# A change to a kernel

A Trainium2 kernel in Tile. Each change is traced through the code before it is run; then its result is given, and at the end why.

## The inputs

From the reference program:

~~~python
D_MODEL = 1024
BATCH = 1
SEQ = 512
DEPTH = 2
N_MIXERS = 2
N_LAYERS_A = (DEPTH + 1) // 2
N_LAYERS_B = DEPTH // 2
A_HEADS = 4
A_QK_DIM = D_MODEL // (2 * A_HEADS)
A_V_DIM = D_MODEL // A_HEADS
A_CHUNK = 128
A_HQ = A_HEADS * A_QK_DIM
A_HV = A_HEADS * A_V_DIM
A_IN_COLS = 2 * A_HQ + 2 * A_HV + 2 * A_HEADS
B_HEADS = 8
B_HEAD_DIM = D_MODEL // (2 * B_HEADS)
B_V_DIM = 2 * B_HEAD_DIM
B_ROT_DIM = B_HEAD_DIM // 4
ROPE_THETA = 500000.0
Q_BLOCK = 128
B_IN_COLS = 3 * D_MODEL
N_EXPERTS = 16
N_GROUPS = 4
EXPERTS_PER_GROUP = N_EXPERTS // N_GROUPS
TOP_K = 2
D_EXPERT = 512
MOE_BLOCK = 128
EPS = 1e-6
kernel_name = "hybrid_mlstm_diffattn_grouped_moe"
_drawn_inputs = setup_inputs
def setup_inputs(seed: int = 0) -> dict:
    key = jax.random.key(seed)
    ks = jax.random.split(key, 24)
    f32 = jnp.float32
    nrm = lambda k, shape, s: jax.random.normal(k, shape, f32) * s
    offs = jax.random.randint(ks[2], (BATCH, 1), 0, 4096, dtype=jnp.int32)
    positions = offs + jnp.arange(SEQ, dtype=jnp.int32)[None, :]
    f_bias = jnp.linspace(3.0, 6.0, A_HEADS, dtype=f32)[None, :] + nrm(ks[8], (N_LAYERS_A, A_HEADS), 0.1)
    i_bias = nrm(ks[9], (N_LAYERS_A, A_HEADS), 0.1)
    return {
        "x": nrm(ks[0], (BATCH, SEQ, D_MODEL), 1.0),
        "c": nrm(ks[1], (BATCH, D_MODEL), 1.0),
        "positions": positions,
        "norm1": 1.0 + nrm(ks[3], (DEPTH, D_MODEL), 0.02),
        "norm2": 1.0 + nrm(ks[4], (DEPTH, D_MODEL), 0.02),
        "w_ada": nrm(ks[5], (DEPTH, D_MODEL, 6 * D_MODEL), 0.5 * D_MODEL ** -0.5),
        "b_ada": nrm(ks[6], (DEPTH, 6 * D_MODEL), 0.02),
        "a_w_in": nrm(ks[7], (N_LAYERS_A, D_MODEL, A_IN_COLS), D_MODEL ** -0.5),
        "a_b_if": jnp.concatenate([i_bias, f_bias], axis=-1),
        "a_h_norm": 1.0 + nrm(ks[10], (N_LAYERS_A, A_HV), 0.02),
        "a_w_out": nrm(ks[11], (N_LAYERS_A, A_HV, D_MODEL), A_HV ** -0.5),
        "b_w_in": nrm(ks[12], (N_LAYERS_B, D_MODEL, B_IN_COLS), D_MODEL ** -0.5),
        "b_q_norm": 1.0 + nrm(ks[13], (N_LAYERS_B, B_HEAD_DIM), 0.02),
        "b_k_norm": 1.0 + nrm(ks[14], (N_LAYERS_B, B_HEAD_DIM), 0.02),
        "b_lam_q1": nrm(ks[15], (N_LAYERS_B, B_HEAD_DIM), 0.1),
        "b_lam_k1": nrm(ks[16], (N_LAYERS_B, B_HEAD_DIM), 0.1),
        "b_lam_q2": nrm(ks[17], (N_LAYERS_B, B_HEAD_DIM), 0.1),
        "b_lam_k2": nrm(ks[18], (N_LAYERS_B, B_HEAD_DIM), 0.1),
        "b_o_norm": 1.0 + nrm(ks[19], (N_LAYERS_B, B_V_DIM), 0.02),
        "b_w_out": nrm(ks[20], (N_LAYERS_B, D_MODEL, D_MODEL), D_MODEL ** -0.5),
        "w_router": nrm(ks[21], (D_MODEL, N_EXPERTS), D_MODEL ** -0.5),
        "router_bias": nrm(ks[22], (N_EXPERTS,), 0.01),
        "moe_w_gu": nrm(ks[23], (DEPTH, N_EXPERTS, D_MODEL, 2 * D_EXPERT), D_MODEL ** -0.5),
        "moe_w_down": nrm(jax.random.fold_in(key, 99), (DEPTH, N_EXPERTS, D_EXPERT, D_MODEL), D_EXPERT ** -0.5),
    }
def setup_inputs(seed=0):
    import zlib
    import numpy as np
    out = dict(_drawn_inputs(seed))
    spreads = {}
    factors = {'norm1': 2.78,
     'a_h_norm': 3.254,
     'b_q_norm': 8.0,
     'b_k_norm': 8.0,
     'b_lam_q1': 2.977,
     'b_lam_k1': 3.399,
     'b_lam_q2': 3.238,
     'b_lam_k2': 4.015,
     'b_o_norm': 5.079}
    for name, (base, spread) in spreads.items():
        noise = np.random.default_rng([zlib.crc32(name.encode()), seed]).standard_normal(out[name].shape)
        drawn = base * np.exp(spread * noise) if base else spread * noise
        out[name] = __import__('jax').numpy.asarray(drawn.astype(out[name].dtype))
    for name, factor in factors.items():
        out[name] = (out[name] * factor).astype(out[name].dtype)
    return out
~~~

## The kernel

This version passes the check below. Parts that the changes do not touch are left out, as marked.

~~~python
import math
from contextlib import ExitStack, nullcontext
from itertools import chain, islice
import numpy as np
import concourse.bass as bass
import concourse.tile as tile
from concourse import mybir
from concourse.bass import ds
from concourse._compat import with_exitstack
F32 = mybir.dt.float32
F32R = mybir.dt.float32r
BF16 = mybir.dt.bfloat16
# ... lines 13 to 15 left out
AX = mybir.AxisListType
PSUM = bass.MemoryType.PSUM
DRAM = bass.MemoryType.DRAM
P = 128
S = 512
D = 1024
NT = S // P
NK = D // P
# ... lines 24 to 41 left out
CS = 64
N_RAW = 4
# ... lines 44 to 52 left out
def trunk(ctx, tc, x, c, positions, norm1, norm2, w_ada, b_ada, a_w_in, a_b_if, a_h_norm, a_w_out,
# ... lines 54 to 56 left out
    V, A, T, G, SP = nc.vector, nc.scalar, nc.tensor, nc.gpsimd, nc.sync
    const = ctx.enter_context(tc.tile_pool(name="const", bufs=1))
    raws = ctx.enter_context(tc.tile_pool(name="raws", bufs=N_RAW))
    wsp = ctx.enter_context(tc.tile_pool(name="wsp", bufs=3))
    small = ctx.enter_context(tc.tile_pool(name="small", bufs=2))
    dram = ctx.enter_context(tc.tile_pool(name="dram", bufs=1, space=DRAM))
# ... lines 63 to 69 left out
    def t_tile(name):
        return ps_t.tile([P, 512], F32, tag="t", name=name)
    queue = []
    clock = [0, 0]
    def later(delay, fn):
        clock[1] += 1
        queue.append((clock[0] + delay * 1.5, clock[1], fn))
    def run_first():
        first = min(queue, key=lambda q: q[:2])
        queue.remove(first)
        first[2]()
    def step(most=2):
        clock[0] += 1
        for _ in range(most):
            if queue and min(q[0] for q in queue) <= clock[0]:
                run_first()
    def drain():
        while queue:
            clock[0] = max(clock[0], min(q[0] for q in queue))
            run_first()
    ordered = tc.keep_in_program_order
    live = {}
    def take(what, most):
        while live.get(what, 0) >= most:
            run_first()
        live[what] = live.get(what, 0) + 1
    def give(what):
        live[what] -= 1
    start = wsp.tile([P, 4, P], F32, tag="whi", name="start")
    crow, vrow, vrow2, jp = start[0:NK, 0], start[:, 1], start[0:16, 2], start[:, 3]
    SP.dma_start(crow, c.rearrange("o (r p) -> (o r) p", p=P))
    xt = []
    for t in range(NT):
        x_t = const.tile([P, D], F32, name=f"x{t}")
        SP.dma_start(x_t, x[0, t * P:(t + 1) * P, :])
        xt.append(x_t)
        if t < 3:
            SP.dma_start((vrow[0:96], vrow[96:112], vrow2)[t],
                         (b_ada, norm1, norm2)[t].rearrange("l (r p) -> (l r) p", p=P))
    def past(dst):
        G.iota(dst, pattern=[[1, P]], base=0, channel_multiplier=-1, allow_small_or_imprecise_dtypes=True)
    ident = const.tile([P, P], F32, name="ident")
    before = const.tile([P, P], BF16, name="before")
    ones_b = const.tile([P, P], BF16, name="ones_b")
    V.memset(ones_b, 1.0)
    ones_f = const.tile([P, P], F32, name="ones_f")
    V.memset(ones_f, 1.0)
    nhalf = const.tile([P, 16], F32, name="nhalf")
    V.memset(nhalf, -0.5)
    past(jp)
    V.tensor_scalar(ident, jp, 0.0, None, op0=ALU.is_equal)
    V.tensor_scalar(before, jp, 0.0, None, op0=ALU.is_gt)
    pc = t_tile("pc")
    T.transpose(pc[:, 0:NK], crow, ident[0:NK, 0:NK])
    cact = const.tile([P, NK], F32, name="cact")
    A.activation(cact, pc[:, 0:NK], AF.Silu)
    cpad = wsp.tile([P, NK, 32], F32, tag="wlo", name="cpad", bufs=N_LO)
    V.memset(cpad, 0.0)
    V.tensor_copy(cpad[:, :, 0], cact)
    pv = t_tile("pv")
    T.transpose(pv[:, 0:112], vrow[0:112, :], ident[0:112, 0:112])
    T.transpose(pv[:, 112:128], vrow2, ident[0:16, 0:16])
    vcol = const.tile([P, P], F32, name="vcol")
    V.tensor_copy(vcol, pv[:, 0:P])
    badc = vcol[:, 0:96].rearrange("p (l j k) -> p l j k", l=2, j=6)
    n1c = vcol[:, 96:112].rearrange("p (l k) -> p l k", l=2)
    n2c = vcol[:, 112:128].rearrange("p (l k) -> p l k", l=2)
    wrt = const.tile([P, NK, NE], F32, name="wrt")
    rbias = const.tile([P, NE], F32, name="rbias")
    eidx = const.tile([P, NE], F32, name="eidx")
    left = const.tile([P, EPG, EPG], F32, name="left")
    jidx = const.tile([P, 16, NE], F32, name="jidx")
    full = const.tile([1, NT, NE], F32, name="full")
    twin = const.tile([CS, P], F32, name="twin")
    hoff = const.tile([P, 1], F32, name="hoff")
    marks = const.tile([P, 2, NT, 2], F32, name="marks")
    gw = const.tile([P, 2, NT], F32, name="gw")
    awr = const.tile([P, NK, NE], F32, name="awr")
    swr = const.tile([P, NE], F32, name="swr")
    slot = const.tile([P, P], F32, name="slot")
    h2ds, yds = [], []
    for l in range(2):
        h2ds.append(dram.tile([S, D], F32, name=f"h2d{l}"))
        yds.append(dram.tile([2 * S, D], F32, name=f"yd{l}"))
    def hold(dst, kt=NK - 1):
        G.tensor_copy(dst, mod[0:dst.shape[0], 0, 0, kt:kt + 1])
    def moe_constants():
        ints = dict(allow_small_or_imprecise_dtypes=True)
        hold(wrt[:, 0, 0:1])
        hold(rbias[:, 0:1])
        SP.dma_start(wrt, w_router.rearrange("(k p) e -> p k e", p=P))
        SP.dma_start(rbias, router_bias.rearrange("(o e) -> o e", o=1).to_broadcast([P, NE]))
        G.iota(eidx, pattern=[[1, NE]], base=0, channel_multiplier=0, **ints)
        G.iota(left, pattern=[[1, EPG], [-1, EPG]], base=0, channel_multiplier=0, **ints)
        V.tensor_scalar(left, left, 0.0, None, op0=ALU.is_gt)
        G.iota(jidx, pattern=[[1, 16], [0, NE]], base=0, channel_multiplier=0, **ints)
        G.iota(full, pattern=[[P, NT], [0, NE]], base=0, channel_multiplier=0, **ints)
        V.tensor_copy(twin[:, 0:CS], ident[0:CS, 0:CS])
        V.tensor_copy(twin[:, CS:], ident[0:CS, 0:CS])
        V.memset(hoff[0:CS], 2.0 * OOB)
        V.memset(hoff[CS:], 2.0 * OOB + 1.0)
        for q in range(2):
            mq = marks[:, q].rearrange("p (k t) c -> p k t c", k=2)
            G.iota(mq[:, :, :, 0], pattern=[[1, 2], [2 * P, 2]], base=4 * P * q - OOB, channel_multiplier=2, **ints)
            G.iota(mq[:, :, :, 1], pattern=[[0, 2], [P, 2]], base=2 * P * q - OOB, channel_multiplier=1, **ints)
        G.iota(slot, pattern=[[1, P]], base=0, channel_multiplier=0, **ints)
    loads, last, act_last = [], [], []
    def load(src, a, n, name, where=None, after=None):
        pool, tag, bufs = where or (raws, "raw", N_RAW)
        raw = pool.tile([P, a, n], F32, tag=tag, name=name, bufs=bufs)
        if after is not None:
            G.tensor_copy(raw[:, 0, 0:1], after)
        with tc.issue_after(last[0].ins) if last else nullcontext():
            loads.append(SP.dma_start(raw, src))
        return raw
    def split(raw, a, n, name, on=V):
        hi = wsp.tile([P, a, n], F32R, tag="whi", name=name + "h")
        lo = wsp.tile([P, a, n], F32R, tag="wlo", name=name + "l", bufs=N_LO)
        A.activation(hi, raw, AF.Copy)
        on.tensor_tensor(lo, raw, hi.bitcast(F32), op=ALU.subtract)
        return hi, lo
    def triple(p0, p1, xh, xl, hi, lo, first, last):
        hi, lo = hi.rearrange("p o n -> p (o n)"), lo.rearrange("p o n -> p (o n)")
        order = [(ps, n, i) for i in range(3) for n, ps in enumerate((p0, p1))]
        for ps, n, i in sorted(order, key=lambda o: o[1]) if last else order:
            w = (hi, lo, hi)[i][:, n * 512:(n + 1) * 512]
            T.matmul(ps, (xh, xh, xl)[i], w, start=first and i == 0, stop=last and i == 2)
    wk = lambda w: w.rearrange("(k p) n -> p k n", p=P)
    room = [None, 2, []]
    mod = const.tile([P, 2, 6, NK], F32, name="mod")
# ... lines 200 to 231 stand in the diff
            ps = (y_tile, t_tile)[hf](f"rowada{j}{hf}")
            for ch in range(2):
                raw = load(wk(w_ada[0, ch * 512:(ch + 1) * 512, j * D + hf * 512:j * D + (hf + 1) * 512]), 4, 512,
                           f"ada0{j}{hf}{ch}", where[2 * i + ch])
                for k in range(4):
                    T.matmul(ps[k * 32:(k + 1) * 32], cpad[:, ch * 4 + k], raw[:, k], start=ch == 0, stop=ch == 1)
            row = room[0].tile([P, 512], F32, tag="acc", name=f"row0{j}{hf}", bufs=2)
            if i:
                A.activation(row, ps, AF.Copy)
            else:
                V.tensor_copy(row, ps)
            rows.append(row)
        def sums():
            ps = t_tile(f"psada0{hf}")
            for i, row in enumerate(rows[::-1]):
                for k in range(4):
                    T.matmul(ps[:, i * 4 + k:i * 4 + k + 1], row[:, k * P:(k + 1) * P], ones_f[:, 0:1], start=True,
                             stop=True)
            c4 = slice(hf * 4, hf * 4 + 4)
            V.tensor_tensor(mod[:, 0, 0:2, c4], ps[:, 0:8].rearrange("p (a k) -> p a k", a=2), badc[:, 0, 0:2, c4],
                            op=ALU.add)
        return sums
    def modulation_parts(l):
        for i, j in (((0, 2), (0, 3), (0, 4), (0, 5), (1, 0), (1, 1)), ((1, 2), (1, 3), (1, 4), (1, 5)))[l]:
            yield from ada(i, j)
    def modscale(l, j, nrm, name):
        a = small.tile([P, NK], F32, tag="modscale", name=name, bufs=4)
        V.tensor_scalar(a, mod[:, l, j], 1.0, None, op0=ALU.add)
        V.tensor_tensor(a, a, nrm, op=ALU.mult)
        return a
    def rowbcast(dst, col):
        for hf in range(2):
            ps = y_tile("psrow")
            for k in range(4):
                T.transpose(ps[:, k * P:(k + 1) * P], col[:, hf * 4 + k:hf * 4 + k + 1].to_broadcast([P, P]), ident)
            A.activation(dst[:, hf * 512:(hf + 1) * 512], ps, AF.Copy)
    def rstd_of(src, ncol, count, name, pows=[]):
        r = small.tile([P, ncol], F32, tag=f"rstd{ncol}", name=name, bufs=4)
        V.tensor_scalar(r, src, 1.0 / count, EPS, op0=ALU.mult, op1=ALU.add)
        pows.append(G.tensor_tensor(r, r, nhalf[:, 0:ncol], op=ALU.pow))
        return r
    def normed_T(l, t, pool, junk, dst, rows, bank):
        ss = small.tile([P, 1], F32, tag="ss", name=f"ss{l}{t}", bufs=4)
        A.activation(junk, xt[t], AF.Square, accum_out=ss)
        r = rstd_of(ss, 1, D, f"r{l}{t}")
        ps = [bank(f"hT{l}{t}{hf}") for hf in range(2)]
        for kt in range(NK):
            T.transpose(ps[kt // 4][:, kt % 4 * P:(kt % 4 + 1) * P], xt[t][:, kt * P:(kt + 1) * P], ident)
        row = rows[t // 2][:, t % 2 * P:(t % 2 + 1) * P]
        T.transpose(row, r.to_broadcast([P, P]), ident)
        rrow = pool.tile([P, P], F32, tag="rot", name=f"rrows{l}{t}", bufs=2)
        A.activation(rrow, row, AF.Copy)
        for hf in range(2):
            V.tensor_tensor(dst[:, hf * 4:hf * 4 + 4], ps[hf].rearrange("p (k t) -> p k t", k=4),
                            rrow[:, None, :].to_broadcast([P, 4, P]), op=ALU.mult)
# ... lines 287 to 292 left out
    def scale_of(l, k4):
        a1 = small.tile([P, 4], F32, tag="modscale", name=f"a1_{l}{k4.start}", bufs=4)
        V.tensor_scalar(a1, mod[:, l, 1, k4], 1.0, None, op0=ALU.add)
        V.tensor_tensor(a1, a1, n1c[:, l, k4], op=ALU.mult)
        return [a1[:, k:k + 1] for k in range(4)]
    def in_parts(hi, lo, x):
        A.activation(hi, x, AF.Copy)
        V.tensor_tensor(lo, x, hi.bitcast(F32), op=ALU.subtract)
    def modulated(xT, h, hf):
        a1 = scale_of(0, slice(hf * 4, hf * 4 + 4))
        for k in range(4):
            x, sh = xT[:, hf * 4 + k], mod[:, 0, 0, hf * 4 + k:hf * 4 + k + 1]
            V.tensor_scalar(x, x, a1[k], sh, op0=ALU.mult, op1=ALU.add)
            in_parts(*channels(h, hf * 4 + k), x)
    def modulated_tokens(x, h, t, a1):
        for kt in range(NK):
            sh = mod[:, 1, 0, kt:kt + 1]
            if kt % 2:
                V.tensor_scalar(x[:, kt], x[:, kt], a1[kt], sh, op0=ALU.mult, op1=ALU.add)
            else:
                A.activation(x[:, kt], x[:, kt], AF.Identity, scale=a1[kt], bias=sh)
            if kt % 4 == 3:
                in_parts(*(p[:, kt - 3:kt + 1] for p in tokens(h, t)), x[:, kt - 3:kt + 1])
    def half_to_T(row, hf, dhi, dlo, name):
        ps = t_tile(name)
        for k in range(4):
            kt = hf * 4 + k
            T.transpose(ps[:, k * P:(k + 1) * P], row[:, kt * P:(kt + 1) * P], ident)
        pv3 = ps.rearrange("p (k t) -> p k t", k=4)
        A.activation(dhi, pv3, AF.Copy)
        V.tensor_tensor(dlo, pv3, dhi.bitcast(F32), op=ALU.subtract)
    def rows_to_T(row, dhi, dlo, name):
        for hf in range(2):
            half_to_T(row, hf, *(d[:, hf * 4:hf * 4 + 4] for d in (dhi, dlo)), f"{name}{hf}")
    def strip(w, col0, name, mix, n=512, first=None):
        a = 1024 // n
        for k0 in range(0, NK, 2 * a):
            raw = load(wk(w[k0 * P:(k0 + 2 * a) * P, col0:col0 + n]), 2 * a, n, f"{name}w{k0}",
                       first and first[k0 // (2 * a)])
            for k in (0, a):
                yield k0 + k, split(raw[:, k:k + a], a, n, f"{name}s{k0 + k}", G if name in ("qk0", "b00") else V)
                next(mix, None)
    def proj_rows(at, w, col0, evac, name, mix, n=512, by_token=False):
        ps = [mm_tile(f"{name}p{t}")[:, 0:n] for t in range(NT)]
        def products(t, kt0, hi, lo):
            a = 1024 // n
            for k in range(a):
                kt = kt0 + k
                xh, xl = at(t, kt)
                T.matmul(ps[t], xh, hi[:, k], start=kt == 0, stop=False)
                T.matmul(ps[t], xh, lo[:, k], start=False, stop=False)
                T.matmul(ps[t], xl, hi[:, k], start=False, stop=kt == NK - 1)
            if kt0 + a == NK:
                evac(t, ps[t])
            step()
        if by_token:
            parts = list(strip(w, col0, name, mix, n))
            for t in range(NT):
                for kt0, (hi, lo) in parts:
                    products(t, kt0, hi, lo)
        else:
            for kt0, (hi, lo) in strip(w, col0, name, mix, n):
                for t in range(NT):
                    products(t, kt0, hi, lo)
    def proj_cols(hs, w, col0, evac, name, mix, first=None):
        ps = [mm_tile(f"{name}p{h}") for h in range(4)]
# ... lines 359 to 370 left out
    def out_proj(l, half, grow, h, turned, w_out, kept, mods, done):
        ts = (2 * half, 2 * half + 1)
        ps = {(t, n): mm_tile(f"po{l}{t}{n}") for t in ts for n in range(2)}
        parts = {}
        def products(t, kt):
            while (t, kt) not in turned:
                run_first()
            triple(ps[t, 0], ps[t, 1], *(p[:, kt] for p in tokens(h, t)), *parts[kt], kt == 0, kt == NK - 1)
            if kt == NK - 1:
                for n in range(2):
                    cols = slice(n * 512, (n + 1) * 512)
                    if half == 0:
                        V.tensor_tensor(ps[t, n], ps[t, n], grow[:, cols], op=ALU.mult)
                    V.tensor_tensor(xt[t][:, cols], xt[t][:, cols], ps[t, n], op=ALU.add)
                done(t)
            step()
        for ch in range(4):
            if half == 0:
                kept.append(load(wk(w_out[ch * 256:(ch + 1) * 256, :]), 2, D, f"wo{l}{ch}"))
            raw = kept[ch]
            for k in range(2):
                kt = ch * 2 + k
                parts[kt] = split(raw[:, k:k + 1], 1, D, f"wos{l}{half}{kt}")
                if half == 0:
                    G.tensor_tensor(raw[:, k], raw[:, k], grow, op=ALU.mult)
                if kt < NK - 3:
                    for t in ts:
                        products(t, kt)
                if k:
                    next(mods, None)
        for t in ts:
            for kt in range(NK - 3, NK):
                products(t, kt)
    def mlstm(outer, mods):
        w_in = a_w_in[0]
        h = operand(outer, [P, 4, S], "a")
        at = lambda t, kt: [x[:, t * P:(t + 1) * P] for x in channels(h, kt)]
        with ExitStack() as st:
            soon = st.enter_context(tc.tile_pool(name="soon0", bufs=1))
            pool = st.enter_context(tc.tile_pool(name="mls", bufs=1))
            room[0:2] = soon, 2
            xT = pool.tile([P, NK, S], F32, tag="xnT", name="xnT0")
            rows = [y_tile(f"rrow0{i}") for i in range(2)]
            for t in range(NT):
                normed_T(0, t, pool, pool.tile([P, D], F32, tag="xn", name=f"sq0{t}"), xT[:, :, t * P:(t + 1) * P], rows, mm_tile)
# ... lines 416 to 430 left out
            SP.dma_start(wg_raw, wk(w_in[:, 3072:3080]))
            bif = pool.tile([P, 2 * AH], F32, name="bif")
            hn = pool.tile([P, D], F32, name="hn")
            later(12, moe_constants)
# ... lines 435 to 438 left out
            def gates_split():
# ... lines 440 to 442 left out
                SP.dma_start(hn, a_h_norm[0:1, :].to_broadcast([P, D]))
                wg = pool.tile([P, NK, 4 * AH], F32R, name="wg")
                G.tensor_copy(wg[:, :, 0:8], wg_raw)
                G.tensor_tensor(wg[:, :, 8:16], wg_raw, wg[:, :, 0:8].bitcast(F32), op=ALU.subtract)
                later(8, lambda: gates_logits(wg))
            def gates_logits(wg):
                psg = t_tile("psg")
# ... lines 450 to 454 left out
                A.activation(gT, psg[0:16], AF.Copy)
                later(2, lambda: gates_turn(gT))
            def gates_turn(gT):
                ps = t_tile("psgT")
                for t in range(NT):
                    T.transpose(ps[:, t * 16:t * 16 + 16], gT[:, t * P:(t + 1) * P], ident[0:16, 0:16])
# ... lines 461 to 475 left out
                later(7, lambda: gates_sums(ig, lf))
            def gates_sums(ig, lf):
                psb = t_tile("psb")
                lf2 = lf.rearrange("p t h -> p (t h)")
                T.matmul(psb[:, 0:NCH], upto_f, lf2, start=True, stop=True)
                T.matmul(psb[:, NCH:2 * NCH], ones_f, lf2, start=True, stop=True)
# ... lines 482 to 484 left out
                later(3, gates_rows)
            def gates_rows():
                psa = t_tile("psa")
                T.transpose(psa[0:NCH, 0:P], av.rearrange("p t h -> p (t h)"), ident)
# ... lines 489 to 492 left out
                later(3, lambda: gates_cols(cm))
            def gates_cols(cm):
                psm = t_tile("psm")
                T.transpose(psm[:, 0:NCH], cm, ident[0:NCH, 0:NCH])
                T.transpose(psm[:, NCH:2 * NCH], cm[:, P - 1:P].to_broadcast([NCH, P]), ident[0:NCH, 0:NCH])
# ... lines 498 to 513 left out
                A.activation(enm, enm, AF.Exp, scale=-1.0)
# ... lines 515 to 517 left out
            for j, dst, scale in ((0, qT, 1.0), (1, kT, 128.0 ** -0.5)):
                proj_cols(h, w_in, j * 512,
                          lambda h, ps, dst=dst, scale=scale: A.activation(dst[:, h], ps, AF.Copy, scale=scale),
# ... lines 521 to 525 left out
            later(8, lambda: attention_constants(pool))
            hrows = [pool.tile([P, 2, D], F32, tag="h8", name=f"hrow{q}", bufs=2) for q in range(2)]
# ... lines 528 to 533 left out
            cs = [slice(i * P, (i + 1) * P) for i in range(NT)]
            sTs, qis, ready, kw = {}, {}, {}, {}
            def prep(g, i):
                hs = (2 * g, 2 * g + 1)
                ps = t_tile(f"nm{g}{i}")
                for n, h in enumerate(hs):
                    T.transpose(ps[:, n * P:(n + 1) * P], nm[:, i, h:h + 1].to_broadcast([P, P]), ident)
                    if i:
                        T.transpose(ps[:, (2 + n) * P:(3 + n) * P], ie[:, i, h:h + 1].to_broadcast([P, P]), ident)
# ... lines 543 to 545 left out
                if i:
                    qis[g, i] = pool.tile([P, 2, P], F32, tag="qi", name=f"qi{g}{i}", bufs=2)
                    V.tensor_tensor(qis[g, i], ps[:, 2 * P:].rearrange("p (h t) -> p h t", h=2),
                                    qT[:, 2 * g:2 * g + 2, cs[i]], op=ALU.mult)
                for n, h in enumerate(hs):
                    A.activation(dT[:, n], dT[:, n], AF.Exp, bias=av[:, i, h:h + 1])
                py = y_tile(f"s{g}{i}")
                for n, h in enumerate(hs):
                    T.matmul(py[:, n * P:(n + 1) * P], kT[:, h, cs[i]], qT[:, h, cs[i]], start=True, stop=True)
                sTs[g, i] = pool.tile([P, 2, P], F32, tag="sT", name=f"sT{g}{i}", bufs=3)
                V.tensor_tensor(sTs[g, i], py[:, 0:2 * P].rearrange("p (h t) -> p h t", h=2), dT, op=ALU.mult)
            def kprep(g, i):
                take("kws", 2)
                kw[g, i] = kws[len(kw) % 2]
                ps = t_tile(f"k{g}{i}")
                for n in range(2):
                    T.transpose(ps[:, n * P:(n + 1) * P], kT[:, 2 * g + n, cs[i]], ident)
# ... lines 563 to 565 left out
            def numer(g, i):
                num = nums[i]
                for n in range(2):
# ... lines 569 to 573 left out
                    A.activation(num[:, n], pn[:, 0:ADV + 1], AF.Copy)
# ... lines 575 to 580 left out
                for n in range(2):
                    junk = pool.tile([P, ADV], BF16, tag="jk", name=f"jk{i}{n}", bufs=1)
                    A.activation(junk, num[:, n, 0:ADV], AF.Square, scale=r[:, n:n + 1], accum_out=ss[:, n:n + 1])
# ... lines 584 to 604 left out
            def pair(g):
                for i in range(NT):
                    later(1 + 4 * i, lambda i=i: prep(g, i))
                    later(5 + 4 * i, lambda i=i: numer(g, i))
                    if i < NT - 1:
                        later(2 + 4 * i, lambda i=i: kprep(g, i))
                        later(6 + 4 * i, lambda i=i: update(g, i))
            def evac_v(t, ps, s):
                A.activation(va[:, t, 2 * s:2 * s + 2, 0:ADV], ps.rearrange("p (h d) -> p h d", h=2), AF.Copy)
# ... lines 614 to 618 left out
            for s in range(2):
                proj_rows(at, w_in, 1024 + s * 512, lambda t, ps, s=s: evac_v(t, ps, s), f"v{s}",
# ... lines 621 to 623 left out
                proj_rows(at, w_in, 2048 + s * 512, lambda t, ps, s=s: evac_o(t, ps, s), f"o{s}",
# ... lines 625 to 629 left out
            for t in range(NT):
                if t < 2:
                    rows_to_T(hrow(t), *tokens(h2, t), f"ht{t}")
                else:
                    later(3 * t - 3, lambda t=t: rows_to_T(hrow(t), *tokens(h2, t), f"ht{t}"))
# ... lines 635 to 665 left out
    def attention_constants(pool):
        sin, cos = rope_tables(pool)
        lamv = pool.tile([P, 4, BHD], F32, name="lamv")
        for i, v in enumerate((b_lam_q1, b_lam_k1, b_lam_q2, b_lam_k2)):
# ... lines 670 to 672 left out
        nlam = const.tile([P, 1], F32, name="nlam")
        for i in range(2):
            V.tensor_tensor(lamv[:, 2 * i], lamv[:, 2 * i], lamv[:, 2 * i + 1], op=ALU.mult)
            V.tensor_reduce(lam2[:, i:i + 1], lamv[:, 2 * i], axis=AX.X, op=ALU.add)
# ... lines 677 to 679 left out
        onr = const.tile([P, 1], F32, name="onr")
# ... lines 681 to 683 left out
        for nm, w in (("q", b_q_norm), ("k", b_k_norm)):
# ... lines 685 to 687 left out
            wc = const.tile([P, 1], F32, name=f"wc{nm}")
# ... lines 689 to 692 left out
            tab = const.tile([P, NT, 2 * R2], F32, name=f"tab{nm}")
# ... lines 694 to 699 left out
            tabs.append(tab)
            wcol.append(wc)
        att.extend((nlam, onr))
    def attention(outer, mods):
# ... lines 704 to 706 left out
        at = lambda t, kt: [p[:, kt] for p in tokens(h, t)]
        with ExitStack() as st:
            soon = st.enter_context(tc.tile_pool(name="soon1", bufs=1))
            pool = st.enter_context(tc.tile_pool(name="att", bufs=1))
            room[0:2] = soon, 1
# ... lines 712 to 717 left out
            G.memset(maskW[:, 0:S - P], 0.0)
            past(maskW[:, S - P:])
            V.tensor_scalar(maskW[:, S - P:], maskW[:, S - P:], 0.0, NEG, op0=ALU.is_gt, op1=ALU.mult)
            a1 = scale_of(1, slice(0, 4)) + scale_of(1, slice(4, 8))
            rows = [y_tile(f"rrow1{i}") for i in range(2)]
            for t in range(NT):
                x = pool.tile([P, NK, P], F32, tag=f"orow{t}", name=f"xnT1{t}")
                normed_T(1, t, pool, soon.tile([P, D], F32, tag="acc", name=f"sq1{t}"), x, rows, mm_tile if t % 2 else t_tile)
# ... lines 726 to 730 left out
            def evac_qk(t, ps, dst, tab, wc, h0, nh):
# ... lines 732 to 736 left out
                A.activation(row, ps, AF.Copy)
                A.activation(sq, row, AF.Square)
                V.tensor_reduce(ss, sq.rearrange("p (g d) -> p g d", g=ng), axis=AX.X, op=ALU.add)
# ... lines 740 to 748 left out
                def turn():
                    give("qrow")
                    pt = t_tile("qkT")[:, 0:n]
                    for h in range(nh):
                        T.transpose(pt[:, h * P:(h + 1) * P], row[:, h * P:(h + 1) * P], ident)
                    A.activation(heads_of(dst, h0, nh)[:, :, t * P:(t + 1) * P],
                                 pt.rearrange("p (h t) -> p h t", h=nh), AF.Copy, scale=wc)
                later(6, turn)
            def scores(j, h):
# ... lines 758 to 762 left out
                for cc in range(2):
# ... lines 764 to 768 left out
                    V.tensor_tensor_reduce(p[:, 0:n], ps[:, 0:n], maskW[:, S - n:S], scale=1.0, scalar=NEG,
                                           op0=ALU.add, op1=ALU.max, accum_out=mx[:, cc:cc + 1])
                    pr.append(p)
                    V.tensor_scalar(mx[:, cc:cc + 1], mx[:, cc:cc + 1], -0.125, None, op0=ALU.mult)
                    A.activation(p[:, 0:n], p[:, 0:n], AF.Exp, scale=0.125, bias=mx[:, cc:cc + 1],
# ... lines 774 to 779 left out
                later(5, lambda: probs_T(j, h, p0, mx))
            def probs_T(j, h, p0, mx):
# ... lines 782 to 784 left out
                pt = t_tile(f"aT{j}{h}")
                for kb in range(j + 1):
                    T.transpose(pt[:, kb * P:(kb + 1) * P], p0[:, kb * P:(kb + 1) * P], ident)
                aT = pool.tile([P, S], F32, tag="aT", name=f"aTs{j}{h}", bufs=2)
                A.activation(aT[:, 0:n], pt[:, 0:n], AF.Copy)
                later(2, lambda: values(j, h, aT, mx))
            def values(j, h, aT, mx):
                give("aT")
                give("mx")
                po = t_tile(f"o{j}{h}")
# ... lines 795 to 797 left out
                A.activation(orow[j][:, h], po[:, 0:P], AF.Copy, scale=mx[:, 4:5])
# ... lines 799 to 802 left out
                if pending[j, h0] == 0:
                    later(1, lambda: heads_norm(j, h0, nh))
            o2 = []
            def heads_norm(j, h0, nh):
# ... lines 807 to 809 left out
                if o2:
                    later(3, lambda: heads_turn(j, h0, nh))
                else:
                    turns.append((j, h0, nh))
            def heads_turn(j, h0, nh):
# ... lines 815 to 817 left out
                ps = t_tile(f"oT{j}{h0}")
                for k in range(nh):
                    T.transpose(ps[:, k * P:(k + 1) * P], orow[j][:, h0 + k], ident)
                o32 = pool.tile([P, S], F32, tag="aT", name="o32", bufs=2)[:, 0:n]
                A.activation(o32, ps[:, 0:n], AF.Copy, scale=onr)
                o3 = o32.rearrange("p (k t) -> p k t", k=nh)
                hi, lo = (p[:, h0:h0 + nh] for p in tokens(o2[0], j))
                A.activation(hi, o3, AF.Copy)
                V.tensor_tensor(lo, o3, hi.bitcast(F32), op=ALU.subtract)
                turned.update((j, h0 + k) for k in range(nh))
            def heads(js, hs, gap):
                for n, (j, h) in enumerate((j, h) for j in js for h in hs):
                    later(1 + gap * n, lambda j=j, h=h: scores(j, h))
            for h0, nh in ((0, 2), (2, 2), (4, 2), (6, 2)):
                for i, dst in enumerate((qTs, kTs)):
                    proj_rows(at, w_in, i * D + h0 * P,
                              lambda t, ps, dst=dst, i=i: evac_qk(t, ps, dst, tabs[i], wcol[i], h0, nh), f"b{i}{h0}",
                              mods if h0 else iter(()), nh * P, h0 == 0)
                proj_rows(at, w_in, 2 * D + h0 * P,
                          lambda t, ps: A.activation(heads_of(vs, h0, nh)[:, :, t * P:(t + 1) * P],
                                                  ps.rearrange("p (h d) -> p h d", h=nh), AF.Copy), f"bv{h0}",
# ... lines 839 to 842 left out
            o2.append(operand(outer, [P, 2, NK, P], "o2"))
            heads((0, 1), (6, 7), 2)
            for turn in sorted(turns):
                later(1, lambda turn=turn: heads_turn(*turn))
# ... lines 847 to 849 left out
    def ranks(pool, dst, v, n):
# ... lines 851 to 853 left out
        V.tensor_tensor(eq, other, own, op=ALU.is_equal)
        V.tensor_tensor(gt, other, own, op=ALU.is_gt)
        V.tensor_tensor(eq, eq, left[:, None].to_broadcast(shape), op=ALU.mult)
        V.tensor_tensor(gt, gt, eq, op=ALU.add)
        V.tensor_reduce(dst, gt, axis=AX.X, op=ALU.add)
    def route(l, ahead, pool, h2d):
        a2 = modscale(l, 4, n2c[:, l], f"a2_{l}")
        arow, srow = (pool.tile([P, D], F32, name=n) for n in ("arow", "srow"))
        V.tensor_tensor(awr, wrt, a2[:, :, None].to_broadcast([P, NK, NE]), op=ALU.mult)
        pss = y_tile("pssw")
        for kt in range(NK):
            T.matmul(pss[:, 0:NE], mod[:, l, 3, kt:kt + 1].to_broadcast([P, P]), wrt[:, kt], start=kt == 0,
                     stop=kt == NK - 1)
        V.tensor_copy(swr, pss[:, 0:NE])
        for n, (row, col) in enumerate(((arow, a2), (srow, mod[:, l, 3]))):
            if l:
                rowbcast(row, col)
            else:
                later(4 + 2 * n, lambda row=row, col=col: rowbcast(row, col))
# ... lines 873 to 882 left out
        dyn = slice(NS, NE)
        ohb = pool.tile([P, NT, NE], BF16, name="ohb")
        xgs = [ahead.tile([P, D], F32, name=f"xg{i}") for i in range(2)]
        cols = ahead.tile([P, 3, NE], F32, name="cols")
        rk = ahead.tile([P, ND], F32, name="rank")
        sums = cols[:, 0:2].rearrange("p c e -> p (c e)")
# ... lines 889 to 892 left out
        def tile_done(t):
            h2 = pool.tile([P, D], F32, name=f"h2{t}") if t < 2 else xgs[t - 2]
            xT = pool.tile([P, NK, P], F32, tag="h2T", name=f"x2T{t}", bufs=2)
            ss = small.tile([P, 1], F32, tag="ss", name=f"sse{l}{t}", bufs=4)
            A.activation(xT.rearrange("p k t -> p (k t)"), xt[t], AF.Square, accum_out=ss)
            before = pows[-1:]
            rst[t] = rstd_of(ss, 1, D, f"re{l}{t}", pows)
            for n in range(2):
                cols = slice(n * 512, (n + 1) * 512)
                with tc.issue_after((pows[-1] if n else before[0]).ins) if n or before else nullcontext():
                    G.tensor_tensor(h2[:, cols], xt[t][:, cols], arow[:, cols], op=ALU.mult)
            later(1, lambda: turn(t, xT, h2))
        def turn(t, xT, h2):
            for hf in range(2):
                ps = (t_tile if t < 2 else mm_tile)(f"x2T{t}{hf}")
                for k in range(4):
                    kt = hf * 4 + k
                    T.transpose(ps[:, k * P:(k + 1) * P], xt[t][:, kt * P:(kt + 1) * P], ident)
                if hf or t > 1:
                    A.activation(xT[:, hf * 4:hf * 4 + 4], ps.rearrange("p (k t) -> p k t", k=4), AF.Copy)
                else:
                    V.tensor_copy(xT[:, 0:4], ps.rearrange("p (k t) -> p k t", k=4))
            later(1, lambda: logits(t, xT, h2))
        def logits(t, xT, h2):
# ... lines 917 to 923 left out
            later(4, lambda: rows(t, h2))
        def rows(t, h2):
            V.scalar_tensor_tensor(h2, h2, rst[t], srow, op0=ALU.mult, op1=ALU.add)
            G.dma_start(h2d[t * P:(t + 1) * P, :], h2)
        def choose(q):
# ... lines 929 to 941 left out
            V.tensor_reduce(gs.rearrange("p t g -> p (t g)"), pairs, axis=AX.X, op=ALU.max)
# ... lines 943 to 950 left out
            later(1 if q else 8, lambda: place(q, sc, oh))
        def place(q, sc, oh):
# ... lines 953 to 970 left out
            V.tensor_reduce(pk[:, q], tmp4, axis=AX.X, op=ALU.add)
            hot = small.tile([P, 4, P], F32R, tag="sel", name="hot", bufs=1)
# ... lines 973 to 983 left out
            later(1, lambda: weigh(q, sc, oh, tmp, hot))
            if q:
                order()
        def order():
# ... lines 988 to 995 left out
            V.tensor_reduce(rk, perm, axis=AX.X, op=ALU.add)
# ... lines 997 to 1003 left out
            V.tensor_reduce(nb, over.rearrange("p b e -> p (b e)"), axis=AX.X, op=ALU.add)
            V.tensor_copy(past, nb)
        def by_rank(work):
# ... lines 1007 to 1013 left out
            V.tensor_reduce(idf, turned, axis=AX.X, op=ALU.add)
# ... lines 1015 to 1019 left out
            V.tensor_reduce(byrank, moved, axis=AX.X, op=ALU.add)
# ... lines 1021 to 1027 left out
        def weigh(q, sc, oh, tmp, hot):
# ... lines 1029 to 1031 left out
            V.tensor_reduce(w, tmp4, axis=AX.X, op=ALU.add)
# ... lines 1033 to 1039 left out
            V.tensor_reduce(eid[:, q], tmp4, axis=AX.X, op=ALU.add)
# ... lines 1041 to 1048 left out
            else:
                held.append(psg)
        return tile_done, by_rank, xgs, lst, lstd, ids, gates, rows2, twins, count, exc, past, pk, eid
    def overflow_blocks(pool, count, exc, trip):
# ... lines 1053 to 1055 left out
        V.tensor_scalar(nb, exc, 0.0, None, op0=ALU.is_gt)
# ... lines 1057 to 1059 left out
        V.tensor_tensor_scan(cum, ones_f[:, 0:NE], nb, 0.0, op0=ALU.mult, op1=ALU.add)
# ... lines 1061 to 1063 left out
        V.tensor_reduce(eb[:, 0], le, axis=AX.X, op=ALU.add)
        V.tensor_tensor(le, le, nb[:, None, :].to_broadcast([P, 16, NE]), op=ALU.mult)
        V.tensor_reduce(eb[:, 1], le, axis=AX.X, op=ALU.add)
# ... lines 1067 to 1071 left out
        V.tensor_reduce(mine, eb, axis=AX.X, op=ALU.add)
        off = pool.tile([P, 1], F32, name="off")
        V.tensor_tensor(cum, count, exc, op=ALU.subtract)
        V.scalar_tensor_tensor(cum, eidx, mine[:, 0:1], cum, op0=ALU.is_equal, op1=ALU.mult)
        V.tensor_reduce(off, cum, axis=AX.X, op=ALU.add)
        V.scalar_tensor_tensor(off, mine[:, 1:2], float(P), off, op0=ALU.mult, op1=ALU.add)
        return mine, off
    def sequence(l, ids):
        at = {}
# ... lines 1081 to 1096 left out
    class Prefetch:
# ... lines 1098 to 1103 left out
        def more(self, n=1, after=None):
            for part in islice(self.parts, n):
                held = self.n >= self.first_row
                last[:] = loads[-1:] if held else last
                raw = load(part, 2, D, f"we{self.n}", self.slots[self.n % len(self.slots)], after)
# ... lines 1109 to 1116 left out
    def moe(l, pool, grow, fetch, by_rank, xgs, lst, lstd, ids, gates, rows2, twins, count, exc, past, pk, eid):
# ... lines 1118 to 1138 left out
        def gate_up_few(state, part, chunks, nm, meanwhile=None):
            (x,), pgu = state
            for ch in chunks:
                raw = part(ch)
# ... lines 1143 to 1163 left out
        def project_down_few(aT, part, nm):
            py = y_tile("py" + nm)
            for ch in range(2):
                raw = part(ch)
# ... lines 1168 to 1195 left out
        def to_tokens(banks, t, yo, sel, first, last):
            for hf in range(2):
                at = slice(hf * CS, (hf + 1) * CS)
# ... lines 1199 to 1207 left out
        def weights(ch):
            fetch.step()
            raw = fetch.ready.pop(0)
            return lambda k: raw[:, k:k + 1]
        def gate_up(state, part, chunks, nm, meanwhile=None):
# ... lines 1213 to 1215 left out
            for ch in chunks:
                raw = part(ch)
# ... lines 1218 to 1242 left out
        def project_down(ahi, alo, part, nm):
            py = [y_tile("py0" + nm), y_tile("py1" + nm)]
            for ch in range(2):
                raw = part(ch)
# ... lines 1247 to 1259 left out
        def block(e, b, nm):
            msk = pool.tile([P, 8], F32, tag="msk", name="msk")
            mk = pool.tile([P, 8, 3], F32, tag="mk", name="mk")
            at = pool.tile([P, 8], F32, tag="at", name="at")
# ... lines 1264 to 1284 left out
        def overflow():
# ... lines 1286 to 1289 left out
            with tc.For_i(0, nblk, 1):
# ... lines 1291 to 1305 left out
                def product(ps, xs, w):
                    for kt, x in enumerate(xs):
                        raw = part(w, kt)
# ... lines 1309 to 1347 left out
        for hf in range(2):
# ... lines 1349 to 1418 left out
    def layer(l, w_out, st):
        if True:
# ... lines 1421 to 1437 left out
            with tc.tile_pool(name=f"rt{l}", bufs=1, side="right") as pool:
# ... lines 1439 to 1465 left out
def kernel(**inputs):
# ... lines 1467 to 1470 left out
    for name in _INS:
        a = np.ascontiguousarray(inputs[name])
        arrays[f"in_{name}_dram"] = a
        args.append(nc.dram_tensor(f"in_{name}_dram", a.shape, mybir.dt.from_np(a.dtype), kind="ExternalInput").ap())
    for i, (shape, dtype) in enumerate(_OUTS):
        dt = mybir.dt.from_np(np.dtype(dtype))
        args.append(nc.dram_tensor(f"out_{i}_dram", shape, dt, kind="ExternalOutput").ap())
# ... lines 1478 to 1482 left out
~~~

## The check

Each version is built for the chip and then run in the instruction-level simulator with its race detector on. The run must end, and the outputs must be finite and agree with the reference within bounds. A version can fail by a data race, a semaphore race, a deadlock, NaN or inf, wrong values, a read of memory that it has not written, or a refusal by the build. The simulator fills memory that was never written with NaN and refuses most reads of bytes that still belong to an earlier tile. Tile gives a tile its slot at its first write; tiles of one tag take their slots in the order in which the code first writes them, while other ready work may be reordered; a deadlock over slots is found when the kernel is built. The race detector takes semaphore waits and drains, with what follows from them, as order. Queue order serves between TensorE's matmuls and transposes, except in the row-tile case below; on another engine it does not order a compute instruction's write after an earlier compute instruction's read, whatever the distance. It also counts as data races, when nothing orders them, two engines on one PSUM bank and 32-partition quadrant, reads included; two matmuls from different row tiles of one tiling mode into one bank and quadrant; and two Pool instructions in which different Q7 cores both read or both write the same 16 partitions, the cores being counted from each operand's start partition. A wait on an engine's compute instruction covers its earlier compute instructions. Most reads of SBUF or PSUM bytes last written under another tensor's name are refused, padding included.

## Change 1, to the kernel above

~~~diff
--- before.py
+++ after.py
@@ -200,32 +200,35 @@
     def ada(l, j):
         if room[2]:
             room[2].pop()()
-        acc = room[0].tile([P, D], F32, tag="acc", name=f"acc{l}{j}", bufs=room[1])
-        for ch in range(4):
-            raw = load(wk(w_ada[l, ch * 256:(ch + 1) * 256, j * D:(j + 1) * D]), 2, D, f"ada{l}{j}{ch}")
-            for k in range(2):
-                kt = ch * 2 + k
-                if kt == 0:
-                    A.activation(acc, raw[:, k], AF.Copy, scale=cact[:, kt:kt + 1])
-                elif k == 0 and l == 0:
-                    V.scalar_tensor_tensor(acc, raw[:, k], cact[:, kt:kt + 1], acc, op0=ALU.mult, op1=ALU.add)
-                else:
-                    A.activation(raw[:, k], raw[:, k], AF.Copy, scale=cact[:, kt:kt + 1])
-                    G.tensor_tensor(acc, acc, raw[:, k], op=ALU.add)
-            if ch == 3:
+        acc = room[0].tile([P, D], F32, tag="acc", name=f"acc{l}{j}", bufs=room[1])[:, 0:512]
+        def products(n, raws):
+            ps = t_tile(f"rowada{l}{j}{n}")
+            for i, raw in enumerate(raws):
+                for hf in range(2):
+                    for k in range(2):
+                        at = (hf * 2 + k) * 32
+                        T.matmul(ps[at:at + 32], cpad[:, (2 * n + i) * 2 + k], raw[:, k, hf * 512:(hf + 1) * 512],
+                                 start=i == 0, stop=i == 1)
+            if n == 0:
+                A.activation(acc, ps, AF.Copy)
+            else:
+                V.tensor_tensor(acc, acc, ps, op=ALU.add)
                 room[2].append(lambda: ada_sums(l, j, acc))
                 later(3, lambda: room[2] and room[2].pop()())
+        raws = []
+        for ch in range(4):
+            raws.append(load(wk(w_ada[l, ch * 256:(ch + 1) * 256, j * D:(j + 1) * D]), 2, D, f"ada{l}{j}{ch}"))
+            if ch % 2:
+                later(3, lambda n=ch // 2, two=raws[-2:]: products(n, two))
             yield
-    def column_sums(dst, accs, name):
-        for i, acc in enumerate(accs):
-            ps = t_tile(f"{name}{i}")
-            for k in range(4):
-                T.transpose(ps[:, k * P:(k + 1) * P], acc[:, k * P:(k + 1) * P], ident)
-            V.tensor_reduce(dst[:, i], ps.rearrange("p (k n) -> p k n", k=4), axis=AX.X, op=ALU.add)
     def ada_sums(l, j, acc):
-        cs = small.tile([P, 2, 4], F32, tag="cs", name=f"cs{l}{j}", bufs=2)
-        column_sums(cs, (acc[:, 0:512], acc[:, 512:]), f"psada{l}{j}")
-        V.tensor_tensor(mod[:, l, j], cs.rearrange("p a k -> p (a k)"), badc[:, l, j], op=ALU.add)
+        ps = t_tile(f"psada{l}{j}")
+        for k in range(4):
+            for hf in range(2):
+                at = slice(hf * 64, hf * 64 + 64)
+                T.matmul(ps[:, hf * 4 + k:hf * 4 + k + 1], acc[at, k * P:(k + 1) * P], ones_f[at, 0:1], start=True,
+                         stop=True)
+        V.tensor_tensor(mod[:, l, j], ps[:, 0:NK], badc[:, l, j], op=ALU.add)
     def ada_half(hf, where):
         rows = []
         for i, j in enumerate((1, 0)):
~~~

### Trace

1. The diff, hunk by hunk.
- `acc` becomes the view `[:, 0:512]` of the same `[P, D]` tile, tag "acc", `bufs=room[1]`.
- The ScalarE/VectorE/GpSimd scale-and-add is replaced by `products(n, raws)`: 8 matmuls into one `t_tile` (PSUM, tag "t", `[P, 512]` F32, one bank), reading `cpad` (pool `wsp`, tag "wlo", `bufs=N_LO`) and two raw tiles (tag "raw", 4 slots), then a copy or an add into `acc`.
- The loads keep their shape `[P, 2, 1024]`. `products` is deferred by `later(3, ...)` after ch 1 and ch 3.
- `column_sums` and tile `cs` go. `ada_sums` now issues 8 one-column matmuls into one `t_tile`, with operands on partitions 0:64 or 64:128.

2. Arithmetic of `products`. For n=0, i=0 the moving operand is raw ch 0, and `cpad[:, k]` gives kt 0, 1. For i=1, kt is 2, 3. For n=1, kt is 4..7. Raw ch holds rows ch·256 + k·128 + p, so kt = 2·ch + k = (2n+i)·2 + k, which matches. The output `at` takes 0, 32, 64, 96 for (hf,k) = (0,0), (0,1), (1,0), (1,1). Each group has its own quadrant, with `start=i == 0`. The Trainium skill, "PSUM — Partial Sum Buffer", states that first_mm clears bits only on the quadrants written, so the four groups are independent. Only column 0 of `cpad` is nonzero, so partitions 0, 32, 64, 96 carry partial sums and all other partitions are written with 0. All 128×512 elements of `ps` are written before `A.activation(acc, ps, AF.Copy)`. The contraction is K=128, a single row tile, so queue order serves.

3. Arithmetic of `ada_sums`. With hf=0, partitions 0:64 are summed (partials at 0 and 32), giving columns k·128.. of the first half in `ps[:, k]`. With hf=1, partitions 64:128 give `ps[:, 4+k]`. Column hf·4+k is channel block kt of `mod[:, l, j]`. The values are right. Both operands start at the same partition, 0 or 64, which is a legal tile position.

4. Row tiles in `ada_sums`. The loop `for k ... for hf` alternates the stationary `acc[0:64]` and `acc[64:128]`. These are two row tiles of one 64-row tiling mode. Each output is `ps[:, c:c+1]` on all 128 partitions of the same tile, so the same bank and all four quadrants. The first pair is column 0 from rows 0–63 and column 4 from rows 64–127. Does anything order them? They are both TensorE instructions with no instruction of another engine between them. Tile gives such a pair queue order only, and queue order does not serve across row tiles. The Trainium skill, "PSUM — Partial Sum Buffer", says different row tiles must not write one bank together, with silently wrong sums at 1–2 columns. This is a data race in every `ada_sums`, provided the kernel builds and the run reaches it.

5. Lifetime of `cpad`. It holds one "wlo" slot from `V.memset(cpad, 0.0)` until its last reader. Before the change, its only printed reader was `ada_half`, at the start of layer 0. Now `products` reads it in every `ada`, including (1,2)..(1,5) from `modulation_parts(1)`, driven by `mods` in the attention projections. So the slot stays held across the mLSTM splits, layer-0 `out_proj` and MoE, and part of attention. Each `split` allocates `lo` with `tag="wlo", bufs=N_LO`. Do these later tiles wait on one fixed slot, or on any free one? The scheduler allocates slots from a free pool, so the other tiles run on N_LO − 1 slots. The value of `N_LO` is in the left-out lines.

6. How many `lo` tiles must be live at once? In the streaming branch of `proj_rows`, each part is consumed by all four t before the next, so one slot suffices. In the `by_token` branch, `parts = list(strip(...))` is used with `h0 == 0` and n = 256. Then a = 4, the k0 loop runs once, and k in (0, 4) gives 2 splits. The matmul order is t0 part 0, t0 part 1, t1 part 0, so 2 `lo` tiles are live together. In `out_proj`, parts 5, 6, 7 are consumed by `for t in ts: for kt in range(NK - 3, NK)`. The code order is t0: 5, 6, 7, then t1: 5, 6, 7, so `lo5` is released only by t1's product, which is coded after t0's use of `lo7`. In that order 3 `lo` tiles and 3 `hi` tiles are live. The figure 3 agrees with `wsp` having `bufs=3` for "whi".

7. Layer-0 `out_proj` runs while `cpad` is still held. Code order would then need 4 "wlo" slots. If N_LO is 3, `lo7` has no slot until `lo5` is released. Is that a true cycle? `products(t1, 5)` writes `ps[t1, n]`, a different tile from t0's. It reads `lo5` and the tokens of t1, and it does not depend on `lo7`. Other ready work may be reordered, so the scheduler can run t1's kt 5 first, release `lo5` and admit `lo7`. One route to a cycle remains: the transposes that make tokens of t1 need "t" slots or evacuations that might sit behind t0's end. The `ps_t` depth is left out. No deadlock follows from the printed lines, though one is possible when N_LO ≤ 3.

8. Raw slots. `products(0)` holds ch 0 and 1, and is traced about 5 `step()` calls later (delay 3·1.5 = 4.5). Meanwhile `strip` loads further "raw" tiles. With 4 slots, two or four ada tiles can be waiting for readers coded later than the next strip's matmuls. The readers depend only on `cpad`, the loads and a "t" slot, so they can be scheduled ahead. The "t" slot must follow tag order: "t" tiles coded earlier are written first, and some of those depend on projections needing a raw slot. That forms a possible cycle. The `ps_t` depth and the exact interleaving are left out, so it stays open.

9. Tracing order. `acc` is first written in `products(0)`, and `products(1)` has a later key in `queue`, so the copy precedes the add. `ada_sums` is now appended only inside `products(1)`. The next `ada` therefore may find `room[2]` empty and run on. With `room[1] = 1` in attention, the next `acc` gets its slot at its `products(0)`. That write waits for the earlier `ada_sums` to release the slot, and `ada_sums` needs a "t" tile that may be coded later than `rowada`'s `ps`. With two or more "t" slots this resolves. If two sums were pending, `pop()` still fires once per append. Whether readers of `mod[:, 0, 2]` or `mod[:, 1, 0:2]` are traced before the now later `ada_sums` depends on left-out `drain` calls.

10. Legality and space. `V.tensor_tensor(acc, acc, ps)` has one PSUM input. The F32 matmuls have N=512 and N=1. Removing `cs` frees a little space, and nothing grows. The removed GpSimd adds carried no wait that other code needs, since Tile tracks `raw` and `acc`.

11. Weighing. A slot deadlock at build (steps 7–9) would be met first, but it is only possible and rests on unseen constants. A premature read of `mod` is likewise only possible. The row-tile conflict of step 4 follows from printed lines on every schedule, at the first `ada_sums(0, 2, acc)`. The forecast is a data race in PSUM between the 0:64 and 64:128 matmuls.

Verdict before the run: it fails with a data race (chance of passing: 6 in 100).

### Result

The version failed with a data race.

~~~text
PsumBankConflict: PSUM bank conflict (core 0): PE WRITE(psada02_736) and the earlier PE WRITE(psada02_736) both use PSUM bank 6, partitions 0-31, and nothing orders them: the earlier instruction is PE instruction #316 and engine PE is only synchronized with PE instructions through #293. PSUM collision: two Tensor Engine matmuls from different row tiles (stationary operands at SBUF partitions 0 and 64, tiling mode 64x128) write the same PSUM bank quadrant (partitions 0-127 and 0-127) without ordering. The PE array runs different row tiles of one tiling mode concurrently; on trn2 this is NRT error 1004 (PSUM_COLLISION) at 4 or more fp32 columns per matmul and silently wrong sums at 1-2 columns.
Prior Instruction I-737 :  PE Matmult wait:S[DVE_49]>=95 out=[dt.float32@psada02_736_set:[[512, 128], [1, 1]]] in=[dt.float32@ones_f_95_set:[[128, 64], [1, 1]], dt.float32@acc02_454_set:[[1024, 64], [1, 128]]] start_tensor_calc=True stop_tensor_calc=True tile_size=(64, 128) tile_position=(0, 0) 
Current Instruction I-738 :  PE Matmult out=[dt.float32@psada02_736_set+4:[[512, 128], [1, 1]]] in=[dt.float32@ones_f_95_set+8192:[[128, 64], [1, 1]], dt.float32@acc02_454_set+65536:[[1024, 64], [1, 128]]] start_tensor_calc=True stop_tensor_calc=True tile_size=(64, 128) tile_position=(64, 0) 
~~~

## Trying a fix

Step 4 of the trace found this fault. I-737 and I-738 are the first pair in `ada_sums`: `acc02` on rows 0:64 into column 0, then rows 64:128 into `psada02+4`, in bank 6 at tile_position (0, 0) and (64, 0). A repair must contract all 128 rows; a half mask supplies that.

~~~diff
--- before.py
+++ after.py
@@ -115,4 +115,8 @@
     ones_f = const.tile([P, P], F32, name="ones_f")
     V.memset(ones_f, 1.0)
+    halves = const.tile([P, 2], F32, name="halves")
+    V.memset(halves, 0.0)
+    V.memset(halves[0:CS, 0:1], 1.0)
+    V.memset(halves[CS:P, 1:2], 1.0)
     nhalf = const.tile([P, 16], F32, name="nhalf")
     V.memset(nhalf, -0.5)
@@ -226,7 +230,6 @@
         for k in range(4):
             for hf in range(2):
-                at = slice(hf * 64, hf * 64 + 64)
-                T.matmul(ps[:, hf * 4 + k:hf * 4 + k + 1], acc[at, k * P:(k + 1) * P], ones_f[at, 0:1], start=True,
-                         stop=True)
+                T.matmul(ps[:, hf * 4 + k:hf * 4 + k + 1], acc[:, k * P:(k + 1) * P], halves[:, hf:hf + 1],
+                         start=True, stop=True)
         V.tensor_tensor(mod[:, l, j], ps[:, 0:NK], badc[:, l, j], op=ALU.add)
     def ada_half(hf, where):
~~~

Every product in `ada_sums` now uses one full row tile, so queue order serves. `halves` selects partials 0 and 32 or 64 and 96; every other row of `acc` is a written zero, so the sums hold. The mask holds 8 bytes of data per partition, less than the removed `cs`. The order of PSUM and slot requests is unchanged. The main remaining risk is a reader of `mod` traced before the now later sum, likely governed by left-out drains. Chance of passing: 77 in 100.

The patched version passed the check.

The patched version passes, so steps 5–9 hid no second fault that the check finds; it was not run on a chip. The patch cures the fault. It keeps the change's matmuls and gives up only the overlap of the two row tiles. "A repair must contract all 128 rows" is too strong: a separate PSUM tile for each half would also keep the row tiles apart. The forecast's "left-out drains" was a guess, marked as likely.

## Why change 1 failed

The deciding rule is in the message and in the Trainium skill, "PSUM — Partial Sum Buffer": different row tiles must not write one bank together, and software has to order them. Before the change, the sums used only 128-row transposes, a single row tile, so queue order sufficed.

A chip would be harmed: one-column matmuls are the case given as silently wrong sums (not run on a chip).

The trace in hindsight. Step 4 decided it and holds, with the right pair and the right columns.

Steps 5–9 rested on left-out lines (`N_LO`, the `ps_t` depth, the `drain` calls). The failing version built and ran as far as the race, so Tile found no slot cycle, even with `cpad` held late. That run did not settle the premature read of `mod` in step 9. The patched version does: it keeps `cpad` in `products` and the same `later(3, ...)` deferral, and its outputs agree with the reference within the check's bounds.

To carry over. When a change slices a matmul's operands to partition ranges such as 0:64 and 64:128, check whether matmuls from the different row tiles write the same PSUM bank and quadrant with nothing but queue order between them. Queue order on TensorE does not separate them when they are of one tiling mode, even when their columns are disjoint.
